# A change to a kernel

A Trainium2 kernel in Tile. Each change is traced through the code before it is run; then its result is given, and at the end why.

## The inputs

From the reference program:

~~~python
D_MODEL = 1024
BATCH = 1
SEQ = 1024
DEPTH = 1
CHUNK = 64
P_DIM = 256
SB_HEAD_DIM = 64
SB_WIDTH = 3 * D_MODEL // 8
SB_HEADS = SB_WIDTH // SB_HEAD_DIM
SB_QBLOCK = 128
ML_HEADS = 4
ML_WIDTH = 3 * D_MODEL // 8
ML_HEAD_DIM = ML_WIDTH // ML_HEADS
CONV_K = 4
SGU_WIDTH = D_MODEL - SB_WIDTH - ML_WIDTH
SGU_GROUPS = 4
SGU_GROUP_DIM = SGU_WIDTH // SGU_GROUPS
SGU_BLOCK = 128
IN_SPLITS = (SB_WIDTH, SB_WIDTH, SB_WIDTH, ML_WIDTH, ML_WIDTH, ML_WIDTH, ML_WIDTH, ML_HEADS, ML_HEADS, SGU_WIDTH, SGU_WIDTH)
N_IN = 3 * SB_WIDTH + 4 * ML_WIDTH + 2 * ML_HEADS + 2 * SGU_WIDTH
N_GROUPS = 4
EXPERTS_PER_GROUP = 8
N_EXPERTS = N_GROUPS * EXPERTS_PER_GROUP
TOP_K = 2
D_EXPERT = D_MODEL // 4
MOE_BLOCK = 512
EPS = 1e-6
kernel_name = "hymba_style_sb_mlstm_gmlp_hmoe_ple"
F32 = jnp.float32
~~~

The reference program's inputs, by name, type and shape:

~~~text
x: float32 [1, 1024, 1024]
p: float32 [1, 1, 1024, 256]
norm1_g: float32 [1, 1024]
w_in: float32 [1, 1024, 3208]
conv_w: float32 [1, 4, 768]
conv_b: float32 [1, 768]
igate_b: float32 [1, 4]
fgate_b: float32 [1, 4]
mnorm_g: float32 [1, 384]
sb_out_g: float32 [1, 384]
sgu_ln_g: float32 [1, 256]
sgu_ln_b: float32 [1, 256]
sgu_w: float32 [1, 4, 128, 128]
sgu_b: float32 [1, 4, 128]
sgu_out_g: float32 [1, 256]
w_out: float32 [1, 1024, 1024]
norm2_g: float32 [1, 1024]
router_gw: float32 [1, 1024, 4]
router_gb: float32 [1, 4]
router_ew: float32 [1, 1024, 32]
router_eb: float32 [1, 32]
w_gate: float32 [1, 32, 1024, 256]
w_up: float32 [1, 32, 1024, 256]
w_down: float32 [1, 32, 256, 1024]
ple_norm_g: float32 [1, 1024]
ple_gate_w: float32 [1, 1024, 1024]
ple_proj_w: float32 [1, 256, 1024]
final_g: float32 [1024]
~~~

## The kernel

This version passes the check below. Parts that the changes do not touch are left out, as marked.

~~~python
import math
from contextlib import ExitStack
import concourse.bass as bass
import concourse.tile as tile
from concourse import mybir
from concourse.bass import ds
from concourse.masks import make_identity
from concourse._compat import with_exitstack
F32 = mybir.dt.float32
F16 = mybir.dt.float16
I32 = mybir.dt.int32
AF = mybir.ActivationFunctionType
OP = mybir.AluOpType
# ... lines 14 to 16 left out
P = 128
S = 1024
D = 1024
NT = S // P
# ... lines 21 to 35 left out
NE = 32
EPG = 8
DE = 256
# ... lines 39 to 54 left out
def hybrid_kernel(ctx, tc, x, p, norm1_g, w_in, conv_w, conv_b, igate_b, fgate_b, mnorm_g, sb_out_g,
# ... lines 56 to 60 left out
    def pool(c, name, bufs=1, side="left", space=None):
# ... lines 62 to 65 left out
    ps = pool(ctx, "ps", 1, space=PSUM)
# ... lines 67 to 69 left out
    def bank(which, name, dt=F32, n=512):
        i = turn.get(which, 0)
        turn[which] = i + 1
        b = which[i % len(which)]
        return ps.tile([P, n], dt, tag="b" + b, name=name)
# ... lines 75 to 79 left out
    def rsq(ms, n, cnt, name, tag):
        a = small.tile([P, n], F32, name=name + "a", tag=tag + "a")
        nc.vector.tensor_scalar(a, ms, 1.0 / cnt, EPS, op0=OP.mult, op1=OP.add)
# ... lines 83 to 89 left out
    def split(hi, lo, src, scale):
        nc.scalar.activation(hi, src, AF.Copy, scale=scale)
        nc.vector.scalar_tensor_tensor(lo, src, scale, hi, op0=OP.mult, op1=OP.subtract)
    def mm3(o, a, w, first, last):
        nc.tensor.matmul(o, a[0], w[0], start=first, stop=False)
# ... lines 95 to 105 left out
    nc.gpsimd.affine_select(negm, negm, pattern=[[-1, P]], compare_op=OP.is_gt, fill=-60000.0,
                            base=0, channel_multiplier=1)
    wmask = const.tile([P, P], F32, name="wmask")
    nc.vector.memset(wmask, 0.0)
    nc.gpsimd.affine_select(wmask, wmask, pattern=[[1, P]], compare_op=OP.is_ge, fill=-1e30,
                            base=0, channel_multiplier=-1)
    tri = const.tile([P, P], F16, name="tri")
    nc.vector.memset(tri, 1.0)
    nc.gpsimd.affine_select(tri, tri, pattern=[[1, P]], compare_op=OP.is_gt, fill=0.0,
                            base=0, channel_multiplier=-1)
# ... lines 116 to 122 left out
    zqk = dram.tile([2 * WM, S], F32, name="zqk")
    zvb = dram.tile([S, HM * (DM + 1)], F32, name="zvb")
    zob = dram.tile([S, WM], F32, name="zob")
    zyc = dram.tile([S, WU], F32, name="zyc")
    mxd = dram.tile([NT * HM, P], F32, name="mxd")
    dcd = dram.tile([NT * HM, 1], F32, name="dcd")
    hn2s = dram.tile([S, 2 * D], F16, name="hn2s")
    h2s = dram.tile([S, D], F32, name="h2s")
    pps = dram.tile([S, D], F32, name="pps")
    tab = dram.tile([S * NE, 4], I32, name="tab")
    ys = dram.tile([2 * S, D], F32, name="ys")
    arena = pool(ctx, "arena").tile([P, 36 * S], F16, name="arena")
# ... lines 135 to 147 left out
        def tile(self, shape, dt, tag, name=None, bufs=None):
            offs = self.tags[tag]
            self.n[tag] += 1
            return view(offs[(self.n[tag] - 1) % len(offs)], shape, dt)
    hTh = view(0, [P, KT, S], F16)
    hTl = view(16384, [P, KT, S], F16)
# ... lines 154 to 156 left out
    def awake(n, which="7"):
        pz = bank(which, f"awake{n}")
# ... lines 159 to 179 left out
    def split_w(W):
        def lo(h, l, st):
            nc.vector.scalar_tensor_tensor(l, st, SW, h, op0=OP.mult, op1=OP.subtract)
            W[3]()
        for n in range(KT // 2):
            if n:
                lo(*W[2][n - 1])
# ... lines 187 to 189 left out
        lo(*W[2][-1])
    def proj(name, m, n, ops, halves=True):
        pz = bank("012", name)
# ... lines 193 to 217 left out
    at = pool(cA, "at", 2, "right")
# ... lines 219 to 243 left out
    def qk_tiles(j):
        if j % 2:
            return [wol[:, 2 * n:2 * n + 2] for n in range(3)]
        return [qkp.tile([P, 2, S], F16, name=f"{n}{j}", tag=n) for n in ("QH", "QL", "KS")]
    QKS = [qk_tiles(0)]
    with ExitStack() as cx:
# ... lines 250 to 261 left out
        def turned(t):
            sl = slice(t * P, t * P + P)
            pts = []
            for k0 in (0, 4):
                pt = bank("56", f"pt{t}{k0}")
# ... lines 267 to 281 left out
        def others_turned():
            pv = bank("56", "pvec")
            nc.tensor.transpose(pv[:, :64], vrow, ident[:64, :64])
            nc.vector.tensor_copy(vec, pv[:, :64])
            pt = bank("56", "psw")
# ... lines 287 to 346 left out
    def sgu(i):
# ... lines 348 to 360 left out
        nc.gpsimd.tensor_tensor(vf, vf, lgb[:, 1], op=OP.add)
        yield
        yield
        pm = bank("012", f"pm{i}")
# ... lines 365 to 368 left out
        for g in range(NG):
            gs = slice(g * 64, g * 64 + 64)
            nc.vector.scalar_tensor_tensor(yc[:, gs], pm[:, gs], vec[:, 46 + g:47 + g], u[:, gs],
                                           op0=OP.add, op1=OP.mult)
# ... lines 373 to 389 left out
        live = []
# ... lines 391 to 425 left out
    def conv_out(pz, jj, half):
        if half == 0:
            cxs[jj] = ev.tile([P, S + 3], F32, name=f"cx{jj}", tag="cx")
# ... lines 429 to 434 left out
        ca = ev.tile([P, S], F32, name=f"ca{jj}", tag="ca", bufs=3)
        cw = lambda tp: vec[:, 16 + 6 * tp + jj:17 + 6 * tp + jj]
        nc.vector.tensor_scalar(ca, cx_[:, 3:], cw(3), vec[:, 40 + jj:41 + jj], op0=OP.mult, op1=OP.add)
        nc.vector.scalar_tensor_tensor(ca, cx_[:, 2:2 + S], cw(2), ca, op0=OP.mult, op1=OP.add)
        yield
        for tp in (1, 0):
            nc.vector.scalar_tensor_tensor(ca, cx_[:, tp:tp + S], cw(tp), ca, op0=OP.mult, op1=OP.add)
        sg = ev.tile([P, S], F32, name=f"cs{jj}", tag="ca", bufs=3)
# ... lines 443 to 455 left out
    def gate_rows():
# ... lines 457 to 466 left out
        pt = bank("012", "grt")
# ... lines 468 to 470 left out
        nc.vector.tensor_scalar(li, pt[:R, 0:P], gb[:, 0:1], None, op0=OP.add)
        nc.vector.tensor_scalar(lf, pt[:R, P:2 * P], gb[:, 1:2], None, op0=OP.add)
# ... lines 473 to 479 left out
        nc.vector.tensor_tensor_scan(m0, lf, li, -1e30, op0=OP.add, op1=OP.max)
        nc.vector.tensor_tensor_scan(ga, one1[:R].to_broadcast([R, P]), lf, 0.0, op0=OP.mult, op1=OP.add)
        yield
        pt = bank("012", "gre")
# ... lines 484 to 486 left out
        be = mi[:, HM + R:2 * R + HM]
        nc.vector.tensor_copy(be, pt[0:1, 0:R])
        for h in range(HM):
            nc.vector.tensor_tensor_scan(mi[:, HM + h:HM + R:HM], be[:, h::HM], pt[0:1, R + h:2 * R:HM], 0.0,
                                         op0=OP.add, op1=OP.max)
        yield
        pt = bank("012", "grm")
# ... lines 494 to 496 left out
        nc.vector.scalar_tensor_tensor(m0, ga, gb[:, 3:4], m0, op0=OP.add, op1=OP.max)
# ... lines 498 to 506 left out
        pt = bank("012", "grc")
        for n, e in enumerate((li, e1, e2, e3)):
# ... lines 509 to 517 left out
        live = [fetch(0), fetch(1)]
# ... lines 519 to 523 left out
    class Step:
        def __init__(self, h, i):
            self.h, self.i, self.n = h, i, (i + 1) * P
        def scores(self):
# ... lines 528 to 531 left out
            for s0 in range(0, n, 512):
                m = min(512, n - s0)
                pz = bank("34", f"z{h}{i}{s0}")
# ... lines 535 to 540 left out
        def clamp(self):
            self.w = 512 if self.n <= 512 else S
            self.zc = at.tile([P, self.w], F32, name=f"zc{self.h}{self.i}", tag=f"zc{self.w}")
            for s0, m, pz in self.z:
                nc.vector.tensor_scalar(self.zc[:, s0:s0 + m], pz[:, :m], 0.125, ZCLAMP, op0=OP.mult, op1=OP.min)
        def softplus(self):
            self.sp = at.tile([P, self.w], F32, name=f"sp{self.h}{self.i}", tag=f"sp{self.w}", bufs=1)
            nc.scalar.activation(self.sp[:, :self.n], self.zc[:, :self.n], AF.Exp)
            nc.scalar.activation(self.sp[:, :self.n], self.sp[:, :self.n], AF.Ln, bias=one1)
        def sums(self):
            n, sp = self.n, self.sp[:, :self.n]
            nc.vector.tensor_tensor_scan(sp[:, ::-1], one1.to_broadcast([P, n]), sp[:, ::-1],
                                         0.0, op0=OP.mult, op1=OP.add)
# ... lines 554 to 556 left out
        def turned(self):
            h, i = self.h, self.i
            self.t = []
            for s0 in range(0, i + 1, 4):
                m = min(4, i + 1 - s0)
                pt = bank("56", f"at{h}{i}{s0}")
# ... lines 563 to 565 left out
        def high(self):
            self.a = []
            for s, (m, pt) in enumerate(self.t):
                ah = at.tile([P, 512], F16, name=f"ah{self.h}{self.i}{s}", tag="ah", bufs=3)
                nc.scalar.activation(ah[:, :m * P], pt[:, :m * P], AF.Copy)
                self.a.append(ah)
        def low(self):
            for s, (m, pt) in enumerate(self.t):
                al = at.tile([P, 512], F16, name=f"al{self.h}{self.i}{s}", tag="al", bufs=3)
                nc.vector.tensor_tensor(al[:, :m * P], pt[:, :m * P], self.a[s][:, :m * P], op=OP.subtract)
                self.a[s] = [(self.a[s][:, b * P:(b + 1) * P], al[:, b * P:(b + 1) * P]) for b in range(m)]
        def values(self):
            self.pa = bank("7", f"av{self.h}{self.i}")[:, :P].rearrange("p (l d) -> p l d", l=2)
            for sb, (ah, al) in enumerate(sum(self.a, [])):
# ... lines 580 to 582 left out
        def finish(self):
            h, i = self.h, self.i
            nc.vector.tensor_reduce(ya[:, i, h * DA:(h + 1) * DA], self.pa.rearrange("p l d -> p d l"),
                                    axis=AX.X, op=OP.add)
# ... lines 587 to 596 left out
    class Rows:
        def __init__(self, c):
            self.c, self.sl, self.early = c, slice(c * P, c * P + P), c < 2
        def tile(self, shape, tag, bufs=1):
            if self.early:
                return wp.tile(shape, F32, tag)
            return m3.tile(shape, F32, name=f"{tag}{self.c}", tag=tag, bufs=bufs)
        def bank(self, which, name):
            return bank("012" if self.early else which, name)
# ... lines 606 to 636 left out
        def decay(self):
            for h in range(HM):
                nc.vector.scalar_tensor_tensor(self.WT[:, h], self.WT[:, h], COLS[:, 0, self.c, h:h + 1], wmask,
                                               op0=OP.add, op1=OP.min)
            nc.scalar.activation(self.WT, self.WT, AF.Exp)
        def scores(self):
            c, qk = self.c, self.qk
            pS = self.bank("2", f"pS{c}")
            for h in range(HM):
                nc.tensor.matmul(pS[:, h * P:(h + 1) * P], qk[:, HM + h], qk[:, h], start=True, stop=True)
            if c < NT - 1:
                pk = self.bank("3", f"pkt{c}")
# ... lines 649 to 657 left out
        def reads(self):
            c = self.c
            pn = self.bank("4", f"pn{c}")
# ... lines 661 to 663 left out
            if c:
                pi = self.bank("5", f"pi{c}")
# ... lines 666 to 668 left out
                nc.vector.tensor_tensor(nd, nd, v97(pn), op=OP.add)
# ... lines 670 to 682 left out
        def state(self):
# ... lines 684 to 686 left out
            pc = self.bank("3", f"pcs{c}")
# ... lines 688 to 692 left out
            else:
                for h in range(HM):
                    nc.vector.scalar_tensor_tensor(Cst[:, h], Cst[:, h], DC[:, c, h:h + 1], pc[:DM, h * 97:(h + 1) * 97],
                                                   op0=OP.mult, op1=OP.add)
# ... lines 697 to 704 left out
        def turned(self):
# ... lines 706 to 708 left out
            for a, y in enumerate((ya[:, t], self.yb)):
                pt = bank("67", f"yt{t}{a}")
# ... lines 711 to 714 left out
            for a, pt in enumerate(pts):
                split(self.yT[:, 0, 4 * a:4 * a + 4], self.yT[:, 1, 4 * a:4 * a + 4], pt, 1.0)
        def out_mm(self, nh, j0=0, j1=KT):
            ns = slice(nh * 512, nh * 512 + 512)
            if j0 == 0:
                self.po = bank("01", f"po{self.c}{nh}")
            for j, k in list(enumerate(KMAP))[j0:j1]:
                mm3(self.po, (self.yT[:, 0, j], self.yT[:, 1, j]), (woh[:, k, ns], wol[:, k, ns]), j == 0, j == KT - 1)
        def residual(self, nh):
            t = self.c
            if nh == 0:
                self.h2 = o3.tile([P, D], F32, name=f"h2{t}", tag="h2")
            ns = slice(nh * 512, nh * 512 + 512)
            nc.vector.scalar_tensor_tensor(self.h2[:, ns], self.po, ISW, self.xt[:, ns], op0=OP.mult, op1=OP.add)
            if nh:
                if t < NT - 1:
                    nc.sync.dma_start(h2s[self.sl, :], self.h2)
                tap("h2", lambda d: d[self.sl, :], self.h2)
                self.r = rnorm(self.h2, D, f"ro{t}", "no")
        def normed(self):
            t = self.c
            nc.vector.scalar_tensor_tensor(self.xt, self.h2, self.r, g2, op0=OP.mult, op1=OP.mult)
            self.hl = o2.tile([P, 2, D], F16, name=f"hl{t}", tag="hl")
            nc.scalar.activation(self.hl[:, 0], self.xt, AF.Copy)
            eng = nc.vector if t == NT - 1 else nc.gpsimd
            eng.tensor_tensor(self.hl[:, 1], self.xt, self.hl[:, 0], op=OP.subtract)
            eng = nc.gpsimd if t == NT - 1 else nc.sync
            eng.dma_start(hn2s[self.sl, :], self.hl.rearrange("p a n -> p (a n)"))
        def hidden(self):
            t = self.c
            self.hT = o2.tile([P, 2, KT, P], F16, name=f"h2T{t}", tag="h2T", bufs=1)
            for a in range(2):
                pt = bank("67", f"h2t{t}{a}", F16, 1024)
                for k in range(KT):
                    nc.tensor.transpose(pt[:, k * P:(k + 1) * P], self.hl[:, a, k * P:(k + 1) * P], identh)
                (nc.vector.tensor_copy if a and t < NT - 1 else nc.scalar.copy)(self.hT[:, a], pt.rearrange("p (k t) -> p k t", t=P))
        def logits(self):
            t = self.c
            pr = self.pr = bank("5", f"pr{t}")[:, :72].rearrange("p (a n) -> p a n", a=2)
            for k in range(KT):
                nc.tensor.matmul(pr.rearrange("p a n -> p (a n)"), self.hT[:, 0, k], wr[:, k].rearrange("p a n -> p (a n)"),
                                 start=(k == 0), stop=False)
                nc.tensor.matmul(pr[:, 0, :], self.hT[:, 1, k], wr[:, k, 0], start=False, stop=(k == KT - 1))
        def route(self):
            t = self.c
            ls = small.tile([P, 36], F32, name=f"ls{t}", tag="ls")
            nc.vector.tensor_reduce(ls, self.pr.rearrange("p a n -> p n a"), axis=AX.X, op=OP.add)
            lt = small.tile([P, 36], F32, name=f"lt{t}", tag="lt")
            nc.vector.scalar_tensor_tensor(lt, ls, ISW, rb, op0=OP.mult, op1=OP.add)
            tap("lg", lambda d: d[self.sl, :], lt)
            sm = self.sm = lambda n, name, dt=F32: small.tile([P, n], dt, name=f"{name}{t}", tag=name)
            gl, el = lt[:, 0:4], lt[:, 4:36]
            gm = sm(1, "gm")
            nc.vector.tensor_reduce(gm, gl, axis=AX.X, op=OP.max)
            eq = sm(4, "eq")
            nc.vector.scalar_tensor_tensor(eq, gl, gm, wi, op0=OP.is_equal, op1=OP.mult)
            top = sm(1, "top")
            nc.vector.tensor_reduce(top, eq, axis=AX.X, op=OP.max)
            nc.vector.tensor_scalar(eq, eq, top, -1e30, op0=OP.is_lt, op1=OP.mult)
            em = sm(NE, "em")
            nc.vector.tensor_tensor(em.rearrange("p (g e) -> p g e", e=EPG), el.rearrange("p (g e) -> p g e", e=EPG),
                                    eq.unsqueeze(2).to_broadcast([P, 4, EPG]), op=OP.add)
            mx = sm(8, "mx")
            nc.vector.max(mx, em)
            ix = sm(8, "ix", mybir.dt.uint32)
            nc.vector.max_index(ix, mx, em)
            xf = sm(2, "xf")
            nc.vector.tensor_copy(xf, ix[:, 0:2])
            self.M = [sm(NE, "M1"), sm(NE, "M2")]
            for k in range(2):
                nc.vector.tensor_scalar(self.M[k], ei, xf[:, k:k + 1], None, op0=OP.is_equal)
            self.Mh = sm(NE, "Mh", F16)
            nc.vector.tensor_tensor(self.Mh, self.M[0], self.M[1], op=OP.add)
            self.top, self.lt, self.gm = mx, lt, gm
        def weights(self):
            t, sm, mx = self.c, self.sm, self.top
            gx = sm(4, "gx")
            nc.vector.tensor_scalar(gx, self.lt[:, 0:4], self.gm, None, op0=OP.subtract)
            gs = sm(1, "gs")
            nc.scalar.activation(gx, gx, AF.Exp, accum_out=gs)
            dx = sm(1, "dx")
            nc.vector.tensor_tensor(dx, mx[:, 1:2], mx[:, 0:1], op=OP.subtract)
            nc.scalar.activation(dx, dx, AF.Exp)
            dn = sm(1, "den")
            nc.vector.scalar_tensor_tensor(dn, dx, 1.0, gs, op0=OP.add, op1=OP.mult)
            nc.vector.reciprocal(dn, dn)
            nc.vector.tensor_scalar(vf32[:, t, 0, 2:3], dn, ISW, None, op0=OP.mult)
# ... lines 802 to 814 stand in the diff
            sf = sm(2, "sf")
# ... lines 816 to 833 stand in the diff
            si = self.sm(2, "si", I32)
            for k in range(2):
                nc.gpsimd.tensor_copy(si[:, k:k + 1], self.sf[:, k:k + 1])
                s_ = nc.gpsimd.indirect_dma_start(
                    out=tab, out_offset=bass.IndirectOffsetOnAxis(ap=si[:, k:k + 1], axis=0),
                    in_=vals[:, t, k, :], in_offset=None)
                for o in sc:
                    tc.declare_no_dep(s_.ins, o.ins, reason="distinct rows")
                sc.append(s_)
    def projections():
        jobs = (("wu0", [(CUC, WU)], lambda W: proj_uv(0, W)),
                ("wu1", [(CUC + WU, WU)], lambda W: proj_uv(1, W)),
                ("w1", [(CQA + P, P), (CKA + P, P)], lambda W: proj_qk(1, W, QKS[1], 0, 1)),
                ("wc0", [(CQB, WM)], lambda W: proj_conv(0, W)),
                ("w2", [(CQA + 2 * P, P), (CKA + 2 * P, P)], lambda W: proj_qk(2, W, QKS[2], 0, 1)),
                ("wob", [(COB, WM + 8)], proj_ob),
                ("wc1", [(CKB, WM)], lambda W: proj_conv(1, W)),
                ("wvb", [(CVB, WM)], proj_vb))
        W = load_w(*jobs[0][:2])
        for _ in split_w(W):
            pass
        nxt, sp = None, []
        def run(groups, first, name):
            for g, (mms, then) in enumerate(groups):
                for pz in mms:
                    if pz is not None:
                        fresh.append(then(pz))
                    yield
                if g == first:
                    sp.append(split_w(nxt))
                    side.append(sp[0])
            for g in sp:
                for _ in g:
                    pass
                state[name] = 1
            sp.clear()
        for n, job in enumerate(jobs):
            if job[0] in ("w1", "w2"):
                QKS.append(qk_tiles(int(job[0][1])))
            groups = job[2](W)
            nxt = load_w(*jobs[n + 1][:2]) if n + 1 < len(jobs) else None
            yield from run(groups, 0 if nxt else -1, nxt and jobs[n + 1][0])
            W = nxt
    KMAP = (0, 1, 2, 6, 3, 4, 5, 7)
    T = [Rows(c) for c in range(NT)]
    with tc.manual_schedule(engines=FOUR):
        todo = projections()
        NJ, NS, NSLOT = 88, HA * NT, 56
        steps = [Step(h, i) for h in range(HA) for i in (0, 7, 1, 6, 2, 5, 3, 4)]
        done = 0
        def stage(s, *fns):
            if 0 <= s < NS:
                for f in fns:
                    getattr(steps[s], f)()
        m2, wo = None, w_out_all()
        for s in range(NSLOT + 2):
            if state["sgu"] and state["wvb"]:
                if wo is not None:
                    side.append(wo)
                    wo = None
            if m2 is None and state["conv"] == 6 and state["gates"] and state["vb"] > 1:
                cU.close()
                cL.close()
                cM = ExitStack()
                m2 = pool(cM, "m2", 2)
                for t in range(2):
                    T[t].load_m()
                    T[t].load_y()
                DC = m2.tile([DM, NT, HM], F32, name="DC", bufs=1)
                Cst = m2.tile([DM, HM, DM + 1], F32, name="Cst", bufs=1)
                nc.sync.dma_start(DC, bass.AP(tensor=dcd.tensor, offset=dcd.offset, ap=[[0, DM], [1, HM * NT]])
                                  .rearrange("p (s h) -> p s h", h=HM))
                first = s
            if m2 is not None and s - first in (1, 3):
                side.append(T[(s - first) // 2].chunk())
            for g in fresh:
                if next(g, side) is not side:
                    side.append(g)
            fresh.clear()
            advance(quick)
            stage(s - 7, "finish")
            stage(s - 1, "clamp")
            stage(s - 5, "high")
            stage(s - 3, "weights")
            stage(s - 1, "softplus")
            stage(s - 2, "sums")
            stage(s - 5, "low")
            advance()
            want = min(NJ, NJ * (s + 1) // NSLOT)
            if done < want:
                next(todo)
                done += 1
            stage(s - 6, "values")
            while done < want:
                next(todo)
                done += 1
            stage(s - 4, "turned")
            stage(s, "scores")
            advance(quick)
            if DEBUG:
                print(s, done, state, m2 is not None, wo is None)
        while side:
            advance()
    cA.close()
    for t in T:
        t.early = False
    ready = [view(o, [P, 2 * D], F32) for o in (0, 8192, 16384, 24576, 32768)]
    gpool = Slots(gh=(40960, 49152), gl=(57344, 65536))
    m3 = pool(cM, "m3", 1)
    cO = ExitStack()
    o2 = pool(cO, "o2", 2, "right")
    lo = pool(cO, "lo", 1, "right")
    o3 = pool(cO, "o3", 2, "right")
    g2 = lo.tile([P, D], F32, name="g2")
    wr = lo.tile([P, KT, 2, 36], F16, name="wr")
    rb = lo.tile([P, 36], F32, name="rb")
    T[0].load_x()
    T[1].load_x()
    nc.gpsimd.dma_start(g2, rows(norm2_g, D))
    wrs = view(65536, [P, KT, 36], F32)
    nc.sync.dma_start(wrs[:, :, 0:4], router_gw[0].rearrange("(k q) n -> q k n", q=P))
    nc.sync.dma_start(wrs[:, :, 4:36], router_ew[0].rearrange("(k q) n -> q k n", q=P))
    split(wr[:, :, 0], wr[:, :, 1], wrs, SW)
    nc.gpsimd.dma_start(rb[:, 0:4], rows(router_gb, 4))
    nc.gpsimd.dma_start(rb[:, 4:36], rows(router_eb, 32))
    fill = view(69632, [P, NE * S // P // 4, 4], I32)
    nc.gpsimd.memset(fill, 0)
    nc.gpsimd.memset(fill[:, :, 0:2], BIG)
    for a in range(4):
        nc.gpsimd.dma_start(tab.rearrange("(a q r) c -> a q r c", q=P, a=4)[a], fill)
    wi = lo.tile([P, 4], F32, name="wi")
    nc.gpsimd.iota(wi, pattern=[[-1, 4]], base=4, channel_multiplier=0, allow_small_or_imprecise_dtypes=True)
    ei = lo.tile([P, NE], F32, name="ei")
    nc.gpsimd.iota(ei, pattern=[[1, NE]], base=0, channel_multiplier=0, allow_small_or_imprecise_dtypes=True)
    vals = const.tile([P, NT, 2, 4], I32, name="vals")
    for k in range(2):
        nc.gpsimd.iota(vals[:, :, k, 0], pattern=[[P, NT]], base=0, channel_multiplier=1)
# ... lines 971 to 979 stand in the diff
    nc.gpsimd.iota(tok, pattern=[[P, NT]], base=0, channel_multiplier=1, allow_small_or_imprecise_dtypes=True)
    first = const.tile([P, 2], I32, name="first")
    Macc = const.tile([P, NE], F16, name="Macc")
    nc.vector.memset(Macc, 0.0)
    sc = []
    ysc = []
    class Expert:
        def __init__(self, e, w, g, wx=None, tb=None, xg=None):
            self.e, self.w, self.g, self.wx, self.tb, self.xg = e, w, g, wx, tb, xg
            self.st, self.slot = [None] * 3, [None] * 3
            self.ids = first[:, e:e + 1] if e in (0, 1) else None
        def fetch(self, slot, a, q=nc.sync):
            self.slot[a] = slot
            self.st[a] = slot.rearrange("p (k n) -> p k n", k=KT if a < 2 else 2)
            q.dma_start(self.st[a], self.w[a].rearrange("(k q) n -> q k n", q=P))
        def free(self, a, now=True):
            if now and self.e != "o":
                ready.append(self.slot[a])
        def split_g(self, a, half=None):
            if a == 0 and not half:
                self.gw = [self.g.tile([P, KT, 2 * DE], F16, name=f"g{p_}{self.e}", tag=f"g{p_}") for p_ in "hl"]
            cs = slice(a * DE, (a + 1) * DE)
            ks = slice(0, KT) if half is None else slice(half * 4, half * 4 + 4)
            split(self.gw[0][:, ks, cs], self.gw[1][:, ks, cs], self.st[a][:, ks], SW)
            self.free(a, half != 0)
        def split_d(self):
            if self.e == "o":
                self.dw = [xg.rearrange("p a k n -> p (a k n)").rearrange("p (k n) -> p k n", k=2) for xg in xgs[1:3]]
            elif self.e == 0:
                self.dw = [yaf[:, a * D:(a + 1) * D].bitcast(F16).rearrange("p (k n) -> p k n", k=2) for a in range(2)]
            else:
                self.dw = [self.wx.tile([P, 2, D], F16, name=f"d{p_}{self.e}", tag=f"d{p_}", bufs=NDW) for p_ in "hl"]
            split(self.dw[0], self.dw[1], self.st[2], SW)
            self.free(2)
        def gather(self):
            if self.ids is None:
                self.ids = self.tb[:, 0:1]
            nc.gpsimd.indirect_dma_start(
                out=self.xg.rearrange("p a k n -> p (a k n)"), out_offset=None, in_=hn2s,
                in_offset=bass.IndirectOffsetOnAxis(ap=self.ids, axis=0),
                bounds_check=S - 1, oob_is_err=False)
        def turned(self):
            self.xT = xgs[0] if self.e == "o" else self.wx.tile([P, 2, KT, P], F16, name=f"xT{self.e}", tag="xT", bufs=1)
            for a in range(2):
                pt = bank("01", f"xt{self.e}{a}", F16, 1024)
                for k in range(KT):
                    nc.tensor.transpose(pt[:, k * P:(k + 1) * P], self.xg[:, a, k], identh)
                (nc.vector.tensor_copy if a else nc.scalar.copy)(self.xT[:, a], pt.rearrange("p (k t) -> p k t", t=P))
        def up(self, a=None):
            if not a:
                self.pg = bank("23", f"pg{self.e}")
            cs = slice(0, 2 * DE) if a is None else slice(a * DE, a * DE + DE)
            for k in range(KT):
                mm3(self.pg[:, cs], (self.xT[:, 0, k], self.xT[:, 1, k]), (self.gw[0][:, k, cs], self.gw[1][:, k, cs]),
                    k == 0, k == KT - 1)
        def act(self):
            sg_ = self.wx.tile([P, DE], F32, name=f"sgl{self.e}", tag="sgl", bufs=1)
            nc.scalar.activation(sg_, self.pg[:, :DE], AF.Silu, scale=ISW)
            self.hm = self.wx.tile([P, DE], F32, name=f"hm{self.e}", tag="hm")
            nc.vector.scalar_tensor_tensor(self.hm, self.pg[:, DE:], ISW, sg_, op0=OP.mult, op1=OP.mult)
        def hidden(self):
            ph = bank("4", f"ph{self.e}")
            for k in range(2):
                nc.tensor.transpose(ph[:, k * P:(k + 1) * P], self.hm[:, k * P:(k + 1) * P], ident)
            self.hT = self.wx.tile([P, 2, 2, P], F16, name=f"hT{self.e}", tag="hT")
            split(self.hT[:, 0], self.hT[:, 1], ph[:, :2 * P].rearrange("p (k t) -> p k t", t=P), 1.0)
        def down(self):
            self.pd = []
            for nh in range(2):
                ns = slice(nh * 512, nh * 512 + 512)
                pd = bank("56", f"pd{self.e}{nh}")
                for k in range(2):
                    mm3(pd, (self.hT[:, 0, k], self.hT[:, 1, k]), (self.dw[0][:, k, ns], self.dw[1][:, k, ns]),
                        k == 0, k == 1)
                self.pd.append(pd)
        def scaled(self):
            self.yo = self.wx.tile([P, D], F32, name=f"yo{self.e}", tag="yo", bufs=1 if self.e == "o" else NYO)
            for nh, pd in enumerate(self.pd):
                nc.scalar.activation(self.yo[:, nh * 512:nh * 512 + 512], pd, AF.Copy, scale=self.tb.bitcast(F32)[:, 2:3])
        def scatter(self):
            s_ = nc.gpsimd.indirect_dma_start(
                out=ys, out_offset=bass.IndirectOffsetOnAxis(ap=self.tb[:, 1:2], axis=0),
                in_=self.yo, in_offset=None, bounds_check=2 * S - 1, oob_is_err=False)
            if self.e != "o":
                for o in ysc:
                    tc.declare_no_dep(s_.ins, o.ins, reason="distinct rows")
                ysc.append(s_)
        def run(self):
            for a in range(3):
                self.fetch(self.wx.tile([P, 2 * D], F32, name="wst", tag="wst"), a)
                if a < 2:
                    self.split_g(a)
                else:
                    self.split_d()
            self.gather()
            for f in (self.turned, self.up, self.act, self.hidden, self.down, self.scaled, self.scatter):
                f()
    E = [Expert(e, (w_gate[0, e], w_up[0, e], w_down[0, e]), gpool) for e in range(NE)]
    yaf = ya.rearrange("p t n -> p (t n)")
    parts = [(0, 0), (0, 1), (1, 0), (1, 1), (0, 2)]
    for e in range(NE):
        if e + 2 <= SEQ:
            parts += [(e + 2, 0), (e + 2, 1)]
        if e:
            parts += [(e, 2)]
        if SEQ <= e < NE - 1:
            parts += [(e + 1, 0), (e + 1, 1)]
    def feed(n, q=nc.sync):
        for _ in range(n):
            e, a = parts.pop(0)
            E[e].fetch(ready.pop(0), a, q)
    feed(len(ready))
    def at_(c, f, *a):
        if 0 <= c < NT:
            getattr(T[c], f)(*a)
    with tc.manual_schedule(engines=FOUR):
        T[0].turned()
        T[2].decay()
        T[2].load_y()
        for s in range(2, NT + 1):
            at_(s, "scores")
            at_(s - 1, "turned")
            at_(s + 1, "load_y")
            at_(s - 2, "out_mm", 0)
            at_(s - 3, "normed")
            if s > 2:
                at_(s - 1, "load_x")
            at_(s, "reads")
            at_(s - 4, "hidden")
            at_(s - 2, "residual", 0)
            at_(s - 2, "out_mm", 1)
            at_(s, "scale")
            for i in HALVES.get(s, ()):
                E[i // 4].split_g(i % 4 // 2, i % 2)
                if i % 2:
                    feed(1)
            at_(s, "gated")
            at_(s, "state")
            at_(s - 2, "residual", 1)
            at_(s - 5, "placed")
            at_(s + 1, "decay")
            at_(s - 4, "logits")
            at_(s - 4, "route")
            at_(s - 4, "weights")
            at_(s + 2, "load_m")
        n = NT - 1
        T[n - 2].hidden()
        T[n].out_mm(0)
        T[n - 1].normed()
        T[n - 3].placed()
        T[n - 2].logits()
        T[n].residual(0)
        T[n].out_mm(1)
# ... lines 1133 to 1155 stand in the diff
    fg, g3 = yaf[:, 0:D], yaf[:, D:2 * D]
    ws3 = pool(ctx, "ws3")
    kept, spare = [], [ws3.tile([P, 2 * D], F32, name=f"ws3{i}") for i in range(3)]
    if NWS3 > 3:
        spare.append(pool(ctx, "ws4").tile([P, 2 * D], F32, name="ws4"))
    ws2 = pool(ctx, "ws2", 1, "right")
    c5 = ExitStack()
    xgp = pool(ctx, "xgp", 1, "right")
    tabs = xgp.tile([P, NE, 4], I32, name="tabs")
    cnt = xgp.tile([1, NE], F32, name="cnt")
    mxi = xgp.tile([1, 1], I32, name="mxi")
    cnti = xgp.tile([1, NE], I32, name="cnti")
    mxc = xgp.tile([1, 1], F32, name="mxc")
    zero = const.tile([P, 1], F16, name="zero")
    def counts():
        pcn = bank("2", "pcn")[:, :NE]
        nc.tensor.matmul(pcn, ones, Macc, start=True, stop=True)
        nc.vector.tensor_copy(cnt, pcn[0:1])
        nc.vector.tensor_scalar(zero, Macc[:, 0:1], 0.0, None, op0=OP.mult)
        nc.vector.tensor_reduce(mxc, cnt, axis=AX.X, op=OP.max)
        nc.vector.tensor_copy(cnti, cnt)
        nc.vector.tensor_copy(mxi, mxc)
        nc.gpsimd.dma_start(tabs, tab[0:P * NE].rearrange("(q e) c -> q e c", e=NE))
    xgs = [xgp.tile([P, 2, KT, P], F16, name=f"xg{i}") for i in range(NX - 1)]
    xgs.append(yaf[:, 2 * D:].bitcast(F16).rearrange("p (a k n) -> p a k n", a=2, k=KT))
    spare[3:3] = [ws2.tile([P, 2 * D], F32, name=f"ws2{i}") for i in range(NWS2)]
    ready[0:0] = spare[:EARLY]
    feed(EARLY)
    for e in range(2):
        E[e].xg = xgs[e]
    with tc.manual_schedule(engines=FOUR):
        E[0].gather()
        E[1].gather()
        T[n].weights()
        T[n].send()
        counts()
        for xg in xgs[2:]:
            nc.vector.tensor_copy(xg.rearrange("p a k n -> p (a k n)"), zero.to_broadcast([P, 2 * D]))
        E[0].split_d()
    def at_e(e, f, *a):
        if 0 <= e < NE:
            getattr(E[e], f)(*a)
    over = nc.values_load(mxi, min_val=0, max_val=S)
    with tc.If(over > CAP):
        with tc.tile_pool(name="ovc", bufs=1, side="right") as ovc:
            with tc.For_i(0, NE) as e:
                with tc.For_i(1, S // CAP) as b:
                    n_e = nc.values_load(cnti[:, ds(e, 1)], min_val=0, max_val=S)
                    with tc.If(n_e > b * CAP):
                        tb = ovc.tile([P, 4], I32, name="tbo")
                        nc.gpsimd.dma_start(tb, tab.rearrange("(b q e) c -> b q e c", q=CAP, e=NE)[ds(b, 1), :, ds(e, 1), :]
                                            .rearrange("b q e c -> q (b e c)"))
                        sq = lambda w: w[0, ds(e, 1)].rearrange("o k n -> (o k) n")
                        Expert("o", (sq(w_gate), sq(w_up), sq(w_down)), ovc, ovc, tb, xgs[-1]).run()
    wx = pool(c5, "wx", 2, "right")
    for e in range(NE):
        E[e].tb, E[e].xg, E[e].wx = tabs[:, e], xgs[e % NX], wx
    def refill(e):
        while len(kept) < KEEP(e) and ready:
            kept.append(ready.pop(0))
        feed(min(len(ready), len(parts)))
    def slot():
        return (kept or ready).pop(0)
    h3s = []
    def load_h3(t, q=nc.sync):
        h3 = ((hp, pin, pws)[t // 2] if t < 6 else Y[1]).rearrange("p (t n) -> p t n", t=2)[:, t % 2]
        q.dma_start(h3, h2s[t * P:(t + 1) * P, :])
        h3s.append(h3)
    pg_ = []
    def gate_w(nh, n, *parts):
        if n == 0 and "h" in parts:
            pg_.append([gpool.tile([P, KT, 2 * DE], F16, name=f"pg{a}{nh}", tag=f"g{a}") for a in "hl"])
        hi, lo = (w[:, :, n * DE:(n + 1) * DE] for w in pg_[nh])
        if "h" in parts:
            nc.scalar.activation(hi, pst[2 * nh + n].rearrange("p (k n) -> p k n", k=KT), AF.Copy, scale=SW)
        if "l" in parts:
            nc.vector.scalar_tensor_tensor(lo, pst[2 * nh + n].rearrange("p (k n) -> p k n", k=KT), SW, hi, op0=OP.mult, op1=OP.subtract)
    ptr = {}
    def embed_t(g):
        ptr[g] = bank("27", f"ptr{g}")
# ... lines 1236 to 1240 left out
    class Gate:
        def __init__(self, t):
            self.t, self.sl = t, slice(t * P, t * P + P)
        def embed_mm(self, nh):
# ... lines 1245 to 1247 left out
            pd = bank("47", f"ppd{self.t}{nh}")
# ... lines 1249 to 1258 left out
        def add(self):
            for a in range(2):
                nc.vector.tensor_tensor(self.h3, self.h3, self.y0[:, a], op=OP.add)
# ... lines 1262 to 1266 left out
        def turned(self):
            t = self.t
            self.hT = g5.tile([P, 2, KT, P], F16, name=f"h3T{t}", tag="h3T")
            for k0 in range(0, KT, 4):
                pt = bank("01", f"h3t{t}{k0}")
# ... lines 1272 to 1274 left out
        def mm(self, nh):
            if nh == 0:
                self.gt = g5.tile([P, D], F32, name=f"gt{self.t}", tag="gt")
            self.pg = bank("2356", f"pgt{self.t}{nh}")
            for k in range(KT):
                mm3(self.pg, (self.hT[:, 0, k], self.hT[:, 1, k]), (pg_[nh][0][:, k], pg_[nh][1][:, k]), k == 0, k == KT - 1)
        def gate(self, nh):
            ns = slice(nh * 512, nh * 512 + 512)
            nc.scalar.activation(self.gt[:, ns], self.pg, AF.Tanh, scale=0.5 * ISW)
            nc.vector.scalar_tensor_tensor(self.gt[:, ns], self.gt[:, ns], 1.0, self.pq[:, ns], op0=OP.add, op1=OP.mult)
            nc.vector.scalar_tensor_tensor(self.h3[:, ns], self.gt[:, ns], 0.5, self.h3[:, ns], op0=OP.mult, op1=OP.add)
# ... lines 1286 to 1290 left out
        def out(self):
# ... lines 1292 to 1297 left out
            nc.vector.tensor_tensor(self.sq[:, 0:1], self.sq[:, 0:1], self.sq[:, 1:2], op=OP.add)
# ... lines 1299 to 1310 left out
    with tc.manual_schedule(engines=FOUR):
# ... lines 1312 to 1331 left out
        for e in range(SEQ, NE):
# ... lines 1333 to 1336 left out
            if e == NE - 2:
# ... lines 1338 to 1341 left out
            if e == NE - 1:
# ... lines 1343 to 1359 left out
            if e == NE - 1:
# ... lines 1361 to 1393 left out
        G[0].add()
# ... lines 1395 to 1403 left out
        G[1].add()
        G[1].norm()
        nc.gpsimd.dma_start(fg, rows(final_g, D))
        for t in range(NT + 1):
# ... lines 1408 to 1413 left out
            if t:
                at_g(t + 2, "add")
# ... lines 1416 to 1422 left out
            else:
                G[1].turned()
                G[2].add()
# ... lines 1426 to 1431 left out
def kernel(**inputs):
# ... lines 1433 to 1443 left out
    for i, (shape, dtype) in enumerate(_OUTS):
# ... lines 1445 to 1451 left out
~~~

## The check

Each version is built for the chip and then run in the instruction-level simulator with its race detector on. The run must end, and the outputs must be finite and agree with the reference within bounds. A version can fail by a data race, a semaphore race, a deadlock, NaN or inf, wrong values, a read of memory that it has not written, or a refusal by the build. The simulator fills memory that was never written with NaN and refuses most reads of bytes that still belong to an earlier tile. Tile gives a tile its slot at its first write; tiles of one tag take their slots in the order in which the code first writes them, while other ready work may be reordered; a deadlock over slots is found when the kernel is built.

## Change 1, to the kernel above

~~~diff
--- before.py
+++ after.py
@@ -802,13 +802,13 @@
             nc.vector.scalar_tensor_tensor(vf32[:, t, 1, 2:3], dx, ISW, dn, op0=OP.mult, op1=OP.mult)
         def slots(self, which="4"):
             t, sm, M = self.c, self.sm, self.M
-            pp_ = bank(which, f"ppos{t}")
-            if t:
-                T[t - 1].count(pp_[:, NE:NE + 2])
-                nc.vector.tensor_tensor(early, early, pp_[:, NE:NE + 2], op=OP.add)
-            pp_ = pp_[:, :NE]
+            pp_ = bank(which, f"ppos{t}")[:, :NE]
             nc.tensor.matmul(pp_, tri, self.Mh, start=True, stop=False)
             nc.tensor.matmul(pp_, ones, Macc, start=False, stop=True)
+            at = sm(2, "at")
+            nc.vector.scalar_tensor_tensor(at, self.Mh[:, 0:2], -S, pp_[:, 0:2], op0=OP.mult, op1=OP.add)
+            for e in range(2):
+                nc.vector.tensor_scalar(marked[:, t % 2, e], places, at[:, e:e + 1], None, op0=OP.is_equal)
             nc.vector.tensor_tensor(Macc, Macc, self.Mh, op=OP.add)
             slot = sm(NE, "slot")
             nc.vector.scalar_tensor_tensor(slot, pp_, float(NE), ei, op0=OP.mult, op1=OP.add)
@@ -816,18 +816,16 @@
             for k in range(2):
                 nc.vector.scalar_tensor_tensor(M[k], M[k], 1.0, slot, op0=OP.mult, op1=OP.mult, accum_out=sf[:, k:k + 1])
             self.sf = sf
-        def marks(self):
-            s1 = self.sm(2, "s1")
-            nc.vector.tensor_scalar(s1, self.sf, -1.0, None, op0=OP.add)
-            for e, f in enumerate((self.sf, s1)):
-                nc.vector.tensor_scalar(marked[:, e], places, f[:, 0:1], None, op0=OP.is_equal)
-                nc.vector.scalar_tensor_tensor(marked[:, e], places, f[:, 1:2], marked[:, e], op0=OP.is_equal, op1=OP.add)
-        def count(self, o):
+        def count(self, which="4"):
+            t = self.c
+            pid = bank(which, f"pid{t}")[:, :2]
             for e in range(2):
-                nc.tensor.matmul(o[:, e:e + 1], marked[:, e], tok[:, self.c:self.c + 1], start=True, stop=True)
+                nc.tensor.matmul(pid[:, e:e + 1], marked[:, t % 2, e], tok[:, t:t + 1], start=True, stop=True)
+            nc.vector.tensor_tensor(first if t == NT - 1 else early, early, pid, op=OP.add)
         def placed(self, which="4"):
+            if self.c:
+                T[self.c - 1].count(which)
             self.slots(which)
-            self.marks()
             self.send()
         def send(self):
             t = self.c
@@ -971,9 +969,9 @@
         nc.gpsimd.iota(vals[:, :, k, 1], pattern=[[P, NT]], base=k * S, channel_multiplier=1)
     nc.gpsimd.memset(vals[:, :, :, 3:4], 0)
     vf32 = vals.bitcast(F32)
-    places = lo.tile([P, P], F32, name="places")
-    nc.gpsimd.iota(places, pattern=[[NE, P]], base=0, channel_multiplier=0, allow_small_or_imprecise_dtypes=True)
-    marked = lo.tile([P, 2, P], F16, name="marked")
+    places = lo.tile([P, P], F16, name="places")
+    nc.gpsimd.iota(places, pattern=[[1, P]], base=-S, channel_multiplier=0, allow_small_or_imprecise_dtypes=True)
+    marked = lo.tile([P, 2, 2, P], F16, name="marked")
     early = lo.tile([P, 2], F32, name="early")
     nc.vector.memset(early, 0.0)
     tok = lo.tile([P, NT], F16, name="tok")
@@ -1133,23 +1131,20 @@
         T[n - 2].route()
         T[n - 2].weights()
         T[n - 1].hidden()
-        T[n - 2].placed("01")
+        T[n - 2].placed("23")
         T[n].residual(1)
         T[n - 1].logits()
+        T[n].normed()
         T[n - 1].route()
-        T[n].normed()
         T[n - 1].weights()
-        T[n - 1].placed("01")
+        T[n - 1].placed("23")
         T[n].hidden()
         nc.gpsimd.dma_start(h2s[T[n].sl, :], T[n].h2)
         T[n].logits()
         T[n].route()
-        T[n].slots("01")
-        T[n].marks()
-        pid = bank("2", "pid")[:, :2]
-        T[n].count(pid)
-        nc.vector.tensor_tensor(early, early, pid, op=OP.add)
-        nc.vector.tensor_copy(first, early)
+        T[n - 1].count("2")
+        T[n].slots("3")
+        T[n].count("2")
     cO.close()
     cM.close()
     cR.close()
~~~

### Trace

1. The diff, in order.
 - `slots`: `pp_` is a plain `[:, :NE]` view of bank `which`. The `count` call, the `early` add and `marks` go. A small tile `at` [P, 2] F32 (tag "at") and two writes to `marked[:, t % 2, e]` come in.
 - `count`: opens its own bank tile `pid{t}`, runs two matmuls and adds into `early`, or into `first` for t = 7.
 - `placed`: calls `T[c-1].count(which)` before `slots`.
 - Setup: `places` becomes F16 with values j - 1024, and `marked` becomes [P, 2, 2, P] F16.
 - Tail: the placements of rows 5 and 6 use banks "23" instead of "01". `T[n].normed()` moves ahead of `T[n-1].route()`. The end is count(6) on "2", slots(7) on "3", count(7) on "2", and the `tensor_copy(first, early)` is gone.

2. Does `at` identify the same slots as the old `sf` comparison? `tri` keeps 1 where column minus partition > 0, so `matmul(pp_, tri, self.Mh)` gives token m the number of earlier tokens k < m in expert e, and `ones` with `Macc` adds the earlier rows. `Mh` is M1 + M2, which are distinct one-hots, so it is 0 or 1. For a chosen token `at` = pos - 1024; for another it is pos, at least 0. `places` runs from -1024 to -897. A chosen token with pos 5 gives -1019 and meets j = 5 only. An unchosen one is never negative, so it matches nothing. A chosen token with pos 200 gives -824 and also matches nothing. The old test, sf = 32j or sf - 1 = 32j, marks the same pairs.

3. Are the narrow dtypes exact? Integers up to 2048 are exact in F16, so -1024..-897 and `tok` up to 1023 are exact. The comparison runs in fp32 inside VectorE, and `at` is an F32 pointer scalar. Each output j of `count` sums at most one nonzero product over all rows, so `early` stays an exact integer. The last add takes F32 SBUF and PSUM and writes I32 `first`, an integer value, so conversion loses nothing.

4. Operand legality. `scalar_tensor_tensor(at, self.Mh[:, 0:2], -S, pp_[:, 0:2], ...)` has one F16 SBUF input and one PSUM input. The Trainium skill's PSUM page permits at most one PSUM tensor input on VectorE, which is what this has. The `early` add likewise has only `pid` in PSUM. The immediate `-S` is a Python int where neighbours use floats, as in `float(NE)`. The Trainium skill calls an instruction immediate fp32 and -1024 is representable; no printed line rejects an int, and a small doubt stays with the builder. The GpSimd iota writes SBUF only.

5. Is each row counted exactly once? In the loop s = 2..8 calls `placed` for s - 5 >= 0, so c = 0, 1, 2, 3. The tail places 4, 5, 6. `placed(0)` counts nothing, and `placed(c)` counts c - 1, giving counts 0..5. Then `T[n-1].count("2")` is 6 and `T[n].count("2")` is 7, the only one that writes `first`. `early` was zeroed by memset before the loop. All eight are covered, with the earlier accumulations complete in VectorE order.

6. Does the two-deep `marked` lose data? Row 0 writes half 0. `placed(1)` reads half 0, then writes half 1. A middle trip, `placed(4)`, reads half 1 (row 3) and then writes half 0, last read by count(2) in `placed(3)`. At the end count(6) reads half 0, slots(7) writes half 1, whose reader count(5) was issued in `placed(6)`, and count(7) reads half 1. These are tile accesses that Tile tracks, so each write waits for the older matmul. Nothing is overwritten early.

7. PSUM accumulation. The two `pid` matmuls each use start=True, stop=True on adjacent columns of one bank. The second clears bits over the bank, not data, as the Trainium skill's PSUM page states, and neither column accumulates afterwards. `ppos` now has its bank to itself: tri with start=True, then ones with start=False on the same columns. The group is sound.

8. Could the bank slots deadlock under `manual_schedule`? In the loop bank 4 serves `pn` in `reads`, then `pid{c-1}`, then `ppos{c}`. The VectorE order is the add on `pid`, then `at`, the marks, the `Macc` add and `slot`. TensorE's `ppos` matmul waits for the add, which waits only for the `pid` matmuls ahead of it. The printed `reads` line consumes `pn` before this; some of its lines are left out. In the tail "23" goes 2, 3, 2, 3: pid4, ppos5, pid5, ppos6. Then pid6 is on 2, ppos7 on 3, pid7 on 2, each predecessor read earlier on VectorE. Row 7's `pS`, `pkt` and `pcs` belong to the finished loop. The later `pcn` on 2 follows the write of `first`. No cycle forms.

9. The moved `T[n].normed()`: its `h2` and `r` come from `residual(1)` two calls earlier. `hl7` takes the slot of `hl5`, whose transposes in `T[5].hidden()` come before. VectorE writes `xt`, ScalarE copies, VectorE subtracts: a one-way chain. The GpSimd write of `hn2s` now precedes row 6's scatter issue, and E[0]'s gather still depends on it through the DRAM tile. Row 6's `route` reads `pr6` in bank 5 before `T[7].logits` reuses it.

10. Names and space. `at` in `slots` is local and hides the closed pool only there. `pid{t}` is made once per t. Tag "at" replaces "s1" at the same size. `places` shrinks from 512 to 256 bytes and `marked` grows from 512 to 1024: +256 bytes per partition in `lo`. The whole total cannot be formed from printed lines, so the sum is skipped. `marked`, `early` and `tok` are last used before `cO.close()`, while `first` is in `const`.

11. Weighing: no fault emerged. The riskiest new access is the reuse of `marked[:, t % 2]`, closed by the placement of `count(t-1)` before `self.slots(which)`, with halves alternating. What is left is the integer immediate and 256 bytes of space, both unlikely to bite. The forecast is a pass.

Verdict before the run: it passes the check (chance of passing: 88 in 100).

### Result

The version passed the check.

## Why change 1 passed

A near version deadlocked:

~~~text
DeadlockException: Deadlock detected!
Tile ppos5_6494 (needed by I-6495, InstMatmult from kernel.py::806) is waiting for a slot of tag 'b1' of pool 'ps' (bufs=1); all of that tag's slots are held by po71_6407.
If the tiles on a line above must be live at the same time, raise bufs= for their tag or give some of them another tag.
  line 1442, in kernel: with _tile.TileContext(nc) as tc:
~~~

From that version to this one:

~~~diff
--- before.py
+++ after.py
@@ -1132,5 +1132,5 @@
         T[n - 2].weights()
         T[n - 1].hidden()
-        T[n - 2].placed("01")
+        T[n - 2].placed("23")
         T[n].residual(1)
         T[n - 1].logits()
@@ -1138,5 +1138,5 @@
         T[n - 1].route()
         T[n - 1].weights()
-        T[n - 1].placed("01")
+        T[n - 1].placed("23")
         T[n].hidden()
         nc.gpsimd.dma_start(h2s[T[n].sl, :], T[n].h2)
@@ -1144,5 +1144,5 @@
         T[n].route()
         T[n - 1].count("2")
-        T[n].slots("01")
+        T[n].slots("3")
         T[n].count("2")
     cO.close()
~~~

The place that could most easily break is the tail, where `T[n - 2].placed(...)` stands between `T[n].out_mm(1)` and `T[n].residual(1)`. `out_mm(1)` fills `po71`, and only `residual(1)` reads it.

Rows take two turns of `bank("01", ...)` each, so `po70` is on bank 0 and `po71` on bank 1. `placed` now opens two tiles: `pid4` from `count`, then `ppos5` from `slots`. With `"01"` those fall on bank 0, whose `po70` was read by `residual(0)`, and on bank 1, which `po71` still holds. The message says exactly this: `ppos5` waits for tag `b1`, held by `po71`. The releasing read comes later in the manually scheduled order, behind `slots`, so nothing can free the slot.

`T[n - 2].placed("23")` keeps both tiles off that pair. Banks 2 and 3 were last used in the printed lines by `pS`, `pkt` and `pcs` of the loop. The version before change 1 opened one tile per placement, so the first `placed("01")` took only bank 0, and the second took bank 1 after `residual(1)` had read `po71`. The rule, one slot per bank tag, comes from the code (`pool(ctx, "ps", 1, space=PSUM)`), and the message shows `po71` holding that of `b1`.

On a chip. No chip run of this version is shown, and a pass in the simulator leaves that open.

The trace in hindsight. The forecast was right. Step 8 decided it: it walks `pid4`, `ppos5`, `pid5`, `ppos6` over banks 2, 3, 2, 3. It never names `po71`, live across `T[n - 2].placed(...)`, so why `"01"` had to go is missing, and step 11 ranks `marked` as the riskiest access instead.

Two statements are false. Step 8: "Row 7's `pS`, `pkt` and `pcs`"; `pkt` is opened only under `if c < NT - 1`, and `state` returns for c = NT - 1 before it opens `pcs`, so row 7 has neither. Step 9: "now precedes row 6's scatter issue"; it did before too, since `normed` already stood ahead of `T[n - 1].placed`.

Steps 8 and 10 lean partly on left-out lines. The pass settles the doubts over the integer `-S` and the added 256 bytes.

To carry over. When a change makes a helper open two tiles of a rotating PSUM bank set instead of one, count the turns at each call site under manual scheduling and check that no tile on the next bank still awaits a reader issued after the call.
